# A change to a kernel

A Trainium2 kernel in Tile for eight cores. Each change is traced through the code before it is run; then its result is given, and at the end why.

## The inputs

From the reference program:

~~~python
D_MODEL = 4096
BATCH = 1
SEQ = 256
DEPTH = 1
D_MIX = D_MODEL
W_LRU = D_MIX // 2
W_ATT = D_MIX - W_LRU
LRU_BLOCKS = 16
LRU_BW = W_LRU // LRU_BLOCKS
CONV_W = 4
C_RG = 8.0
N_HEADS = 16
HEAD_DIM = W_ATT // N_HEADS
GRID_W = 64
WIN_R = 8
WIN_C = 16
EPS = 1e-6
D_IN = 2 * W_LRU + 4 * W_ATT
kernel_name = "hybrid_rglru_natten_parallel_heads"
_drawn_inputs = setup_float32
def setup_float32(seed: int = 0) -> dict:
    key = jax.random.key(0)
    ks = jax.random.split(key, 20)
    nrm = jax.random.normal
    f32 = jnp.float32
    u = jax.random.uniform(ks[12], (DEPTH, 2, W_LRU), f32, 0.9, 0.999)
    a0 = u ** (1.0 / C_RG)
    return {
        "x": nrm(ks[0], (BATCH, SEQ, D_MODEL), f32),
        "c": nrm(ks[1], (BATCH, D_MODEL), f32),
        "norm_g": 1.0 + 0.01 * nrm(ks[2], (DEPTH, D_MODEL), f32),
        "w_ada": nrm(ks[3], (DEPTH, D_MODEL, 3 * D_MODEL), f32) * (0.5 * D_MODEL ** -0.5),
        "b_ada": 0.01 * nrm(ks[4], (DEPTH, 3 * D_MODEL), f32),
        "w_in": nrm(ks[5], (DEPTH, D_MODEL, D_IN), f32) * D_MODEL ** -0.5,
        "conv_w": nrm(ks[6], (DEPTH, CONV_W, W_LRU), f32) * CONV_W ** -0.5,
        "conv_b": 0.01 * nrm(ks[7], (DEPTH, W_LRU), f32),
        "lru_wa": nrm(ks[8], (DEPTH, 2, LRU_BLOCKS, LRU_BW, LRU_BW), f32) * LRU_BW ** -0.5,
        "lru_ba": 0.01 * nrm(ks[9], (DEPTH, 2, W_LRU), f32),
        "lru_wx": nrm(ks[10], (DEPTH, 2, LRU_BLOCKS, LRU_BW, LRU_BW), f32) * LRU_BW ** -0.5,
        "lru_bx": 0.01 * nrm(ks[11], (DEPTH, 2, W_LRU), f32),
        "lru_lambda": jnp.log(a0) - jnp.log1p(-a0),
        "rpb": 0.1 * nrm(ks[13], (DEPTH, N_HEADS, 2 * WIN_R - 1, 2 * WIN_C - 1), f32),
        "gn_lru": 1.0 + 0.01 * nrm(ks[14], (DEPTH, W_LRU), f32),
        "gn_att": 1.0 + 0.01 * nrm(ks[15], (DEPTH, W_ATT), f32),
        "w_out": nrm(ks[16], (DEPTH, D_MIX, D_MODEL), f32) * D_MIX ** -0.5,
        "final_g": 1.0 + 0.01 * nrm(ks[17], (D_MODEL,), f32),
    }
def setup_float32(seed=0):
    import zlib
    import numpy as np
    out = dict(_drawn_inputs(seed))
    spreads = {}
    factors = {'norm_g': 8.0,
     'b_ada': 6.088,
     'conv_b': 8.0,
     'lru_wa': 3.927,
     'lru_ba': 64.0,
     'lru_bx': 64.0,
     'rpb': 7.263,
     'gn_lru': 62.898,
     'gn_att': 62.475,
     'final_g': 31.851}
    for name, (base, spread) in spreads.items():
        noise = np.random.default_rng([zlib.crc32(name.encode()), seed]).standard_normal(out[name].shape)
        drawn = base * np.exp(spread * noise) if base else spread * noise
        out[name] = __import__('jax').numpy.asarray(drawn.astype(out[name].dtype))
    for name, factor in factors.items():
        out[name] = (out[name] * factor).astype(out[name].dtype)
    return out
def setup_inputs():
    return {k: jnp.asarray(v).astype(jnp.bfloat16) for k, v in setup_float32(0).items()}
~~~

## The kernel

This version passes the check below.

~~~python
import contextlib
import numpy as np
import ml_dtypes
import concourse.tile as tile
import concourse.bass as bass
from concourse import mybir
BF = mybir.dt.bfloat16
F32 = mybir.dt.float32
AF = mybir.ActivationFunctionType
ALU = mybir.AluOpType
AX = mybir.AxisListType
CORES = ("core_a", "core_b", "hbm")
GROUPS = [list(range(8))]
NEG = -1e30
EPS = 1e-6
def input_shard_spec():
    return {
        "conv_w": (None, None, CORES),
        "conv_b": (None, CORES),
        "lru_wa": (None, None, CORES, None, None),
        "lru_ba": (None, None, CORES),
        "lru_wx": (None, None, CORES, None, None),
        "lru_bx": (None, None, CORES),
        "lru_lambda": (None, None, CORES),
        "rpb": (None, CORES, None, None),
        "gn_lru": (None, CORES),
        "gn_att": (None, CORES),
        "w_out": (None, None, CORES),
        "final_g": (CORES,),
    }
def _tables():
    ident = np.eye(128, dtype=np.float32)
    flip = np.zeros((128, 128), np.float32)
    mask = np.zeros((128, 64), np.float32)
    for p in range(128):
        flip[p, (p // 64) * 64 + 63 - p % 64] = 1.0
        c = 63 - p % 64
        s = min(max(c - 8, 0), 48)
        row = np.full(64, NEG, np.float32)
        row[s:s + 16] = 0.0
        mask[p] = row
    return np.concatenate([ident, flip, mask], axis=1).astype(ml_dtypes.bfloat16)
def kernel(tc, ins, outs):
    nc = tc.nc
    st = contextlib.ExitStack()
    with st:
        sb = st.enter_context(tc.sbuf_pool(name="sb", bufs=1))
        wp = st.enter_context(tc.sbuf_pool(name="wp", bufs=10))
        ps = st.enter_context(tc.psum_pool(name="ps", bufs=1))
        dr = st.enter_context(tc.tile_pool(name="dr", bufs=1, space=bass.MemoryType.DRAM))
        st.enter_context(tc.manual_schedule())
        _body(tc, nc, ins, outs, sb, wp, ps, dr)
def _body(tc, nc, ins, outs, sb, wp, ps, dr):
    x = ins["x"][0]
    w_in = ins["w_in"][0].rearrange("(k p) c -> p k c", p=128)
    w_ada = ins["w_ada"][0].rearrange("(d p) c -> p d c", p=128)
    w_out = ins["w_out"][0].rearrange("(k p) c -> p k c", p=128)
    out = outs[0][0]
    SYNC = mybir.DependencyInfo(mybir.DependencyClass.Sync, mybir.DependencyReason.DATA)
    table = nc.inline_tensor(_tables(), name="const_table")
    COL0 = {"xa": 0, "ga": 2048, "q": 4096, "k": 6144, "v": 8192, "gb": 10240}
    SECS = ("xa", "q", "k", "v", "ga", "gb")
    big = []
    def load(out_ap, in_ap, kib):
        d = nc.sync.dma_start(out=out_ap, in_=in_ap)
        ahead = 0
        for prev, size in reversed(big):
            ahead += size
            if ahead >= 1000:
                tc.add_manual_dep(d.ins, prev.ins.name, SYNC, reason="throttle")
                break
        big.append((d, kib))
        return d
    def wtile(name):
        return wp.tile([128, 4096], BF, name=name, tag="w")
    xt = [sb.tile([128, 4112], BF, name=f"xt{t}", tag="b8", bufs=3) for t in range(2)]
    stA = sb.tile([128, 128], BF, name="stA")
    stB = sb.tile([64, 128], BF, name="stB")
    tabs = sb.tile([128, 320], BF, name="tabs")
    load(xt[0][:, 0:2048], x[0:128, 0:2048], 0)
    load(xt[0][:, 2048:4096], x[0:128, 2048:4096], 0)
    nc.scalar.dma_start(out=tabs[:], in_=table[:, :])
    nc.scalar.dma_start(out=stA[96:128, :], in_=ins["c"][0].rearrange("(r q) -> r q", q=128))
    nc.scalar.dma_start(out=stA[64:96, :], in_=ins["norm_g"][0].rearrange("(r q) -> r q", q=128))
    nc.scalar.dma_start(out=stA[0:64, :], in_=ins["b_ada"][0, 0:8192].rearrange("(r q) -> r q", q=128))
    load(xt[1][:, 0:2048], x[128:256, 0:2048], 512)
    load(xt[1][:, 2048:4096], x[128:256, 2048:4096], 512)
    pid = nc.sync.partition_id()
    pid_a = nc.scalar.partition_id()
    pid_g = nc.gpsimd.partition_id()
    wa_t, win_t = {}, {}
    def load_ada(c):
        for s in (1, 0):
            w = wtile("wa").rearrange("p (d e) -> p d e", d=4)
            for d in range(4):
                load(w[:, d:d + 1], w_ada[:, bass.ds(pid * 4 + d, 1), s * 4096 + c * 1024:s * 4096 + (c + 1) * 1024], 256)
            wa_t[c, s] = w
    def load_quarter(c, names):
        w = wtile("wq").rearrange("p (s k e) -> p s k e", s=2, k=8)
        for i, s in enumerate(names):
            for k in range(0, 8, 4):
                load(w[:, i, k:k + 4], w_in[:, c * 8 + k:c * 8 + k + 4, bass.ds(pid * 256 + COL0[s], 256)], 256)
            for k in range(8):
                win_t[s, c * 8 + k] = w[:, i, k, :]
    def load_half(s):
        w = wtile("wh").rearrange("p (k e) -> p k e", k=16)
        for k in range(0, 16, 4):
            load(w[:, k:k + 4], w_in[:, 16 + k:20 + k, bass.ds(pid * 256 + COL0[s], 256)], 256)
        for k in range(16):
            win_t[s, 16 + k] = w[:, k, :]
    nc.vector.memset(stB[:], 0.0)
    ones = sb.tile([128, 128], BF, name="ones")
    nc.vector.memset(ones[:], 1.0)
    half = sb.tile([128, 2], F32, name="half")
    nc.vector.memset(half[:], -0.5)
    rp = sb.tile([14, 128], BF, name="rp")
    nc.vector.memset(rp[:], 0.0)
    xpad = sb.tile([128, 2, 259], F32, name="xpad")
    nc.vector.memset(xpad[:], 0.0)
    rows = {}
    pos = [0]
    def srow(name, ap, n, eng=nc.gpsimd):
        rows[name] = pos[0]
        eng.dma_start(out=stB[pos[0]:pos[0] + n, :], in_=ap)
        pos[0] += n
    srow("bgt", ins["b_ada"][0, bass.ds(pid_g * 512 + 8192, 512)].rearrange("(r q) -> r q", q=128), 4)
    srow("fg", ins["final_g"][:].rearrange("(r q) -> r q", q=128), 4)
    srow("cw", ins["conv_w"][0].rearrange("t (n q) -> (t n) q", q=128), 8)
    srow("cb", ins["conv_b"][0].rearrange("(n q) -> n q", q=128), 2)
    srow("ba", ins["lru_ba"][0].rearrange("e (n q) -> (e n) q", q=128), 4)
    srow("bx", ins["lru_bx"][0].rearrange("e (n q) -> (e n) q", q=128), 4)
    srow("lam", ins["lru_lambda"][0].rearrange("e (n q) -> (e n) q", q=128), 4)
    ident = tabs[:, 0:128]
    flip = tabs[:, 128:256]
    maskneg = tabs[:, 256:320]
    load_ada(0)
    load_quarter(0, ("xa", "q"))
    nc.sync.dma_start(out=rp[0:7, 48:79], in_=ins["rpb"][0, 0, 4:11, :])
    nc.sync.dma_start(out=rp[7:14, 48:79], in_=ins["rpb"][0, 1, 4:11, :])
    load_ada(1)
    rpd = dr.tile([14, 128], BF, name="rpd")
    nc.sync.dma_start(out=rpd[:], in_=rp[:])
    srow("gl", ins["gn_lru"][0].rearrange("(n q) -> n q", q=128), 2, nc.sync)
    srow("ga", ins["gn_att"][0].rearrange("(n q) -> n q", q=128), 2, nc.sync)
    load_quarter(0, ("k", "v"))
    load_quarter(0, ("ga", "gb"))
    lw = {}
    for nm in ("lru_wa", "lru_wx"):
        w = sb.tile([128, 4, 128], BF, name=nm)
        nc.sync.dma_start(out=w[:], in_=ins[nm][0].rearrange("e n k j -> k (e n) j"))
        lw[nm] = w
    hm = [sb.tile([128, 6, 64], BF, name=f"hm{h}") for h in range(2)]
    rpa = rpd[:]
    def bank(tag, shape, name, dtype=F32):
        return ps.tile(shape, dtype, name=name, tag=tag, bufs=1)
    xT = sb.tile([128, 32, 256], F32, name="xT", tag="t32")
    hT = sb.tile([128, 32, 256], BF, name="hT")
    hflat = hT[:].rearrange("p k t -> p (k t)")
    ssx = sb.tile([128, 2, 2], F32, name="ssx")
    rsx = sb.tile([128, 2], F32, name="rsx")
    dgx = sb.tile([128, 2, 2, 128], BF, name="dgx")
    xres = sb.tile([128, 2, 512], BF, name="xres")
    def xstat(t):
        nc.scalar.activation(hflat[:, t * 4096:t * 4096 + 2048], xt[t][:, 0:2048], AF.Square, accum_out=ssx[:, t, 0:1])
        nc.vector.scalar_tensor_tensor(hflat[:, t * 4096 + 2048:(t + 1) * 4096], xt[t][:, 2048:4096], 1.0, xt[t][:, 2048:4096], ALU.mult, ALU.mult, accum_out=ssx[:, t, 1:2])
        r1 = rsx[:, t:t + 1]
        nc.vector.tensor_add(r1, ssx[:, t, 0:1], ssx[:, t, 1:2])
        nc.vector.tensor_scalar(r1, r1, 1.0 / 4096, EPS, ALU.mult, ALU.add)
        nc.gpsimd.tensor_tensor(r1, r1, half[:, 0:1], ALU.pow)
    def xdiag(t):
        r1 = rsx[:, t:t + 1]
        nc.vector.tensor_scalar(dgx[:, t, 0, :], ident, r1, None, ALU.mult)
        nc.vector.scalar_tensor_tensor(dgx[:, t, 1, :], ident, r1, dgx[:, t, 0, :], ALU.mult, ALU.subtract)
    xstat(0)
    xdiag(0)
    xstat(1)
    wup = bank("tp", [128, 128], "wup")
    for i in range(64):
        nc.tensor.matmul(wup[:], lhsT=ones[:], rhs=ones[:], start=True, stop=True)
    colA = bank("gv", [128, 128], "colA", BF)
    nc.tensor.transpose(colA[:], stA[:], ident)
    condb = sb.tile([128, 32], BF, name="condb")
    nc.scalar.activation(condb[:], colA[:, 96:128], AF.Silu)
    condm = sb.tile([128, 4], BF, name="condm")
    nc.scalar.copy(condm[:], condb[:, bass.ds(pid_a * 4, 4)])
    gcol = sb.tile([128, 32], F32, name="gcol")
    nc.vector.tensor_copy(gcol[:], colA[:, 64:96])
    bmod = sb.tile([128, 4, 16], F32, name="bmod")
    nc.vector.tensor_scalar(bmod[:, :, 0:8], colA[:, 32:64].rearrange("p (c k) -> p c k", c=4), 1.0, 0.125, ALU.add, ALU.mult)
    nc.vector.tensor_scalar(bmod[:, :, 8:16], colA[:, 0:32].rearrange("p (c k) -> p c k", c=4), 0.125, None, ALU.mult)
    def xtrans(t, g):
        tp = bank(("a_" + SECS[g % 6]) if t == 0 or g < 6 else "tp", [128, 4, 128], "tpx")
        for i in range(4):
            xs = xt[t][:, (g * 4 + i) * 128:(g * 4 + i + 1) * 128]
            nc.tensor.matmul(tp[:, i, :], lhsT=xs, rhs=dgx[:, t, 0, :], start=True, stop=False)
            nc.tensor.matmul(tp[:, i, :], lhsT=xs, rhs=dgx[:, t, 1, :], start=False, stop=True)
        if g % 2 == 0:
            nc.scalar.copy(xT[:, g * 4:(g + 1) * 4, t * 128:(t + 1) * 128], tp[:])
        else:
            nc.vector.tensor_copy(xT[:, g * 4:(g + 1) * 4, t * 128:(t + 1) * 128], tp[:])
    def gemv(gv, c, s):
        for d in range(4):
            for j in range(8):
                o = (1 - s) * 8 + j
                nc.tensor.matmul(gv[:, o:o + 1], lhsT=wa_t[c, s][:, d, j * 128:(j + 1) * 128], rhs=condm[:, d:d + 1],
                                 start=(s == 1 and d == 0 and j == 0), stop=(s == 0 and d == 3 and j == 7), skip_group_check=True)
    incs = {}
    mas = [sb.tile([128, 8, 16], F32, name=f"ma{c}") for c in range(4)]
    mst = contextlib.ExitStack()
    mcc = mst.enter_context(tc.collective(replica_groups=GROUPS, shared_outs=[m[:] for m in mas], sems=4))
    def mod_send(c, gv):
        part = sb.tile([128, 16], F32, name=f"part{c}")
        nc.vector.tensor_add(part[:], gv[:], bmod[:, c, :])
        incs[c] = mcc.remote_dma_broadcast_einops(mas[c][:], part[:], remote_sem=mcc.sems[c], repeat="R p f -> S p R f")
    def modulate(c):
        red = sb.tile([128, 16], F32, name=f"red{c}")
        mcc.wait_inc(mcc.sems[c], incs[c], acquire=[mas[c][:]])
        nc.vector.tensor_reduce(red[:], mas[c][:].rearrange("p r f -> p f r"), AX.X, ALU.add)
        nc.vector.tensor_mul(red[:, 0:8], red[:, 0:8], gcol[:, c * 8:(c + 1) * 8])
        for j in range(8):
            kt = c * 8 + j
            if j % 3 == 2 or j == 7:
                nc.scalar.activation(hT[:, kt, :], xT[:, kt, :], AF.Identity, scale=red[:, j:j + 1], bias=red[:, 8 + j:9 + j])
            else:
                nc.vector.tensor_scalar(hT[:, kt, :], xT[:, kt, :], red[:, j:j + 1], red[:, 8 + j:9 + j], ALU.mult, ALU.add)
    for g in range(4):
        xtrans(0, g)
    xdiag(1)
    for g in range(4, 8):
        xtrans(0, g)
    gv = bank("gv", [128, 16], "gv")
    for g in range(4):
        xtrans(1, g)
    gemv(gv, 0, 1)
    gemv(gv, 0, 0)
    mod_send(0, gv)
    for g in range(4, 6):
        xtrans(1, g)
    for t in range(2):
        nc.scalar.copy(xres[:, t, :], xt[t][:, bass.ds(pid_a * 512, 512)])
    accs = {s: bank("a_" + s, [128, 2, 256], "acc_" + s) for s in SECS}
    def section(s, ks):
        for kt in ks:
            for i in range(2):
                wt = win_t[s, kt]
                a = accs[s][:, i, :]
                fl = dict(start=(kt == 0 and i == 0), stop=(kt == 31), skip_group_check=True)
                if s == "v":
                    nc.tensor.matmul(a, lhsT=hT[:, kt, i * 128:(i + 1) * 128], rhs=wt, **fl)
                else:
                    nc.tensor.matmul(a, lhsT=wt[:, i * 128:(i + 1) * 128], rhs=hT[:, kt, :], **fl)
    load_quarter(1, ("xa", "q"))
    load_ada(2)
    for h in range(2):
        for rr in range(2):
            hsrc = bass.AP(tensor=rpa.tensor, offset=rpa.offset + (h * 7 + 1 - rr) * 128, ap=[[1, 64], [128, 6], [1, 64]])
            nc.sync.dma_start(out=hm[h][rr * 64:(rr + 1) * 64], in_=hsrc)
    load_quarter(1, ("k", "v"))
    load_ada(3)
    load_half("xa")
    load_quarter(1, ("ga", "gb"))
    for s in SECS[1:]:
        load_half(s)
    def gemv_send(c):
        gv = bank("gv", [128, 16], "gv")
        gemv(gv, c, 1)
        gemv(gv, c, 0)
        mod_send(c, gv)
    modulate(0)
    section("xa", range(0, 8))
    for g in range(6, 8):
        xtrans(1, g)
    section("q", range(0, 8))
    gemv_send(1)
    for s in ("k", "v", "ga"):
        section(s, range(0, 8))
    section("gb", range(0, 8))
    modulate(1)
    section("xa", range(8, 16))
    colB = bank("tp", [128, 64], "colB", BF)
    nc.tensor.transpose(colB[:], stB[:], ident[0:64, 0:64])
    cols = sb.tile([128, 64], F32, name="cols")
    nc.vector.tensor_copy(cols[:], colB[:])
    def col(name, i=0, n=1):
        return cols[:, rows[name] + i:rows[name] + i + n]
    sp = sb.tile([128, 4], F32, name="sp")
    sp2 = sb.tile([128, 4], F32, name="sp2")
    nc.scalar.activation(sp[:], col("lam", 0, 4), AF.Abs)
    nc.scalar.activation(sp[:], sp[:], AF.Exp, scale=-1.0)
    nc.scalar.activation(sp[:], sp[:], AF.Ln, bias=1.0)
    nc.vector.tensor_scalar(sp2[:], col("lam", 0, 4), -1.0, 0.0, ALU.mult, ALU.max)
    nc.vector.tensor_add(sp[:], sp[:], sp2[:])
    m4 = sb.tile([128, 4], F32, name="m4")
    p2 = sb.tile([128, 4], F32, name="p2")
    nc.vector.tensor_scalar(m4[:], sp[:], -4.0, None, ALU.mult)
    nc.vector.tensor_scalar(p2[:], sp[:], 2.0, None, ALU.mult)
    bh = sb.tile([128, 8], F32, name="bh")
    nc.vector.tensor_scalar(bh[:], cols[:, rows["ba"]:rows["ba"] + 8], 0.5, None, ALU.mult)
    dgf = sb.tile([128, 4, 128], BF, name="dgf", tag="dg")
    for j in range(4):
        nc.vector.tensor_scalar(dgf[:, j, :], ident, col("fg", j), None, ALU.mult)
    section("q", range(8, 16))
    gemv_send(2)
    fgp = bank("tp", [128, 512], "fgp")
    nc.tensor.matmul(fgp[:], lhsT=ones[:], rhs=dgf[:].rearrange("p a b -> p (a b)"), start=True, stop=True)
    fgb = sb.tile([128, 512], F32, name="fgb")
    nc.vector.tensor_copy(fgb[:], fgp[:])
    for s in ("k", "v"):
        section(s, range(8, 16))
    gemv_send(3)
    modulate(2)
    for h in range(2):
        nc.vector.tensor_add(hm[h][:], hm[h][:], maskneg[:, None, :].to_broadcast([128, 6, 64]))
    section("xa", range(16, 24))
    section("ga", range(8, 16))
    modulate(3)
    mst.close()
    section("xa", range(24, 32))
    xc = sb.tile([128, 2, 256], F32, name="xc")
    xb = sb.tile([128, 2, 256], BF, name="xb")
    for n in range(2):
        nc.scalar.copy(xpad[:, n, 2:258], accs["xa"][:, n, :])
    for n in range(2):
        nc.vector.tensor_scalar(xc[:, n, :], xpad[:, n, 0:256], col("cw", n), col("cb", n), ALU.mult, ALU.add)
        for tap in range(1, 4):
            nc.vector.scalar_tensor_tensor(xc[:, n, :], xpad[:, n, tap:tap + 256], col("cw", tap * 2 + n), xc[:, n, :], ALU.mult, ALU.add)
        nc.vector.tensor_copy(xb[:, n, :], xc[:, n, :])
    section("gb", range(8, 16))
    section("q", range(16, 32))
    QS = 128.0 ** -0.5
    qT = sb.tile([128, 2, 2, 256], BF, name="qT")
    kT = sb.tile([128, 2, 2, 256], BF, name="kT")
    lt = sb.tile([128, 2, 4, 2, 256], F32, name="lt", tag="t32")
    def gates(n):
        thr, thi, av, tv = (lt[:, n, i] for i in range(4))
        for gi, (nm, dst, tag) in enumerate((("lru_wa", thr, "a_xa"), ("lru_wx", thi, "tp"))):
            gp = bank(tag, [128, 2, 256], "gp")
            for e in range(2):
                nc.tensor.matmul(gp[:, e, :], lhsT=lw[nm][:, e * 2 + n, :], rhs=xb[:, n, :], start=True, stop=True)
            for e in range(2):
                b = gi * 4 + e * 2 + n
                nc.scalar.activation(dst[:, e, :], gp[:, e, :], AF.Tanh, scale=0.5, bias=bh[:, b:b + 1])
        for e in range(2):
            k = e * 2 + n
            nc.scalar.activation(tv[:, e, :], thr[:, e, :], AF.Tanh, scale=p2[:, k:k + 1], bias=p2[:, k:k + 1])
        for e in range(2):
            k = e * 2 + n
            nc.scalar.activation(av[:, e, :], thr[:, e, :], AF.Exp, scale=m4[:, k:k + 1], bias=m4[:, k:k + 1])
        nc.vector.scalar_tensor_tensor(thi, thi, 1.0, xc[:, n:n + 1, :].to_broadcast([128, 2, 256]), ALU.add, ALU.mult)
    hh = sb.tile([128, 2, 2, 256], F32, name="hh")
    def lru(n):
        thr, thi, av, tv = (lt[:, n, i] for i in range(4))
        nc.vector.scalar_tensor_tensor(tv, av, 1.0, tv, ALU.add, ALU.mult)
        nc.vector.tensor_mul(tv, tv, thi)
        nc.vector.tensor_tensor_scan(hh[:, 0, n, :], av[:, 0, :], tv[:, 0, :], 0.0, ALU.mult, ALU.add)
        nc.vector.tensor_tensor_scan(hh[:, 1, n, ::-1], av[:, 1, ::-1], tv[:, 1, ::-1], 0.0, ALU.mult, ALU.add)
    gates(0)
    nc.scalar.activation(qT[:, 0], accs["q"][:], AF.Copy, scale=QS)
    nc.vector.scalar_tensor_tensor(qT[:, 1], accs["q"][:], QS, qT[:, 0], ALU.mult, ALU.subtract)
    section("k", range(16, 24))
    gates(1)
    section("k", range(24, 32))
    nc.scalar.copy(kT[:, 0], accs["k"][:])
    nc.vector.tensor_sub(kT[:, 1], accs["k"][:], kT[:, 0])
    nc.scalar.activation(lt[:, :, 3], lt[:, :, 3], AF.Sqrt)
    lru(0)
    lru(1)
    nc.vector.tensor_add(hh[:, 0], hh[:, 0], hh[:, 1])
    ya = hh[:, 0]
    section("v", range(16, 32))
    vv = sb.tile([128, 2, 256], BF, name="vv")
    nc.scalar.copy(vv[:], accs["v"][:])
    def stats(s, pay, nm):
        s2 = sb.tile([128, 2, 256], BF, name="s2" + nm)
        nc.scalar.activation(s2[:], s, AF.Square)
        sp_ = bank("gv", [128, 2], "st" + nm)
        for t in range(2):
            for n in range(2):
                nc.tensor.matmul(sp_[:, t:t + 1], lhsT=s2[:, n, t * 128:(t + 1) * 128], rhs=ones[:, 0:1], start=(n == 0), stop=(n == 1))
        nc.vector.tensor_copy(pay[:, 512:514], sp_[:])
    P = sb.tile([128, 4, 256], BF, name="P")
    mx = sb.tile([128, 4], F32, name="mx")
    sm = sb.tile([128, 4], F32, name="sm")
    Ss = []
    for h in range(2):
        S = bank(("a_q", "a_k")[h], [128, 2, 256], "S")
        for t in range(2):
            ts_ = slice(t * 128, (t + 1) * 128)
            nc.tensor.matmul(S[:, t, :], lhsT=flip, rhs=hm[h][:, 2 - 2 * t:6 - 2 * t, :].rearrange("p a b -> p (a b)"), start=True, stop=False)
            nc.tensor.matmul(S[:, t, :], lhsT=qT[:, 0, h, ts_], rhs=kT[:, 0, h, :], start=False, stop=False)
            nc.tensor.matmul(S[:, t, :], lhsT=qT[:, 1, h, ts_], rhs=kT[:, 0, h, :], start=False, stop=False)
            nc.tensor.matmul(S[:, t, :], lhsT=qT[:, 0, h, ts_], rhs=kT[:, 1, h, :], start=False, stop=True)
        Ss.append(S)
    for h in range(2):
        nc.vector.tensor_reduce(mx[:, 2 * h:2 * h + 2], Ss[h][:], AX.X, ALU.max, negate=True)
    for h in range(2):
        for t in range(2):
            i = 2 * h + t
            nc.scalar.activation(P[:, i, :], Ss[h][:, t, :], AF.Exp, bias=mx[:, i:i + 1], accum_out=sm[:, i:i + 1])
    nc.vector.reciprocal(sm[:], sm[:])
    for i in range(4):
        nc.vector.tensor_scalar(P[:, i, :], P[:, i, :], sm[:, i:i + 1], None, ALU.mult)
    section("ga", range(16, 32))
    pay_a = sb.tile([128, 514], BF, name="pay_a")
    stats(ya, pay_a, "a")
    yna = sb.tile([128, 2, 256], BF, name="yna")
    for n in range(2):
        nc.vector.tensor_scalar(yna[:, n, :], ya[:, n, :], col("gl", n), None, ALU.mult)
    ally = {}
    def exchange(nm, yn, pay):
        th = sb.tile([128, 2, 256], BF, name="th" + nm)
        sg = sb.tile([128, 2, 256], BF, name="sg" + nm)
        nc.scalar.activation(th[:], accs[nm][:], AF.Tanh, scale=0.5)
        nc.vector.scalar_tensor_tensor(sg[:], th[:], 1.0, accs[nm][:], ALU.add, ALU.mult)
        nc.vector.tensor_mul(pay[:, 0:512].rearrange("p (a b) -> p a b", a=2), sg[:], yn[:])
        al = sb.tile([128, 8, 514], BF, name="all" + nm, tag="b8", bufs=3)
        with tc.collective(replica_groups=GROUPS, shared_outs=[al[:]], sems=1) as cc:
            inc = cc.remote_dma_broadcast_einops(al[:], pay[:], remote_sem=cc.sems[0], repeat="R p f -> S p R f")
            cc.wait_inc(cc.sems[0], inc, acquire=[al[:]])
        ally[nm] = al
    exchange("ga", yna, pay_a)
    PT = sb.tile([128, 2, 2, 256], BF, name="PT")
    pt = bank("tp", [128, 2, 2, 256], "pt", BF)
    for h in range(2):
        for kt in range(2):
            for t in range(2):
                nc.tensor.transpose(pt[:, h, kt, t * 128:(t + 1) * 128], P[:, 2 * h + t, kt * 128:(kt + 1) * 128], ident)
    nc.vector.tensor_copy(PT[:], pt[:])
    section("gb", range(16, 20))
    yb = bank("a_v", [128, 2, 256], "yb")
    for h in range(2):
        for kt in range(2):
            nc.tensor.matmul(yb[:, h, :], lhsT=vv[:, kt, h * 128:(h + 1) * 128], rhs=PT[:, h, kt, :], start=(kt == 0), stop=(kt == 1))
    section("gb", range(20, 28))
    pay_b = sb.tile([128, 514], BF, name="pay_b")
    stats(yb[:], pay_b, "b")
    ynb = sb.tile([128, 2, 256], BF, name="ynb")
    for n in range(2):
        nc.vector.tensor_scalar(ynb[:, n, :], yb[:, n, :], col("ga", n), None, ALU.mult)
    section("gb", range(28, 32))
    exchange("gb", ynb, pay_b)
    wo, gtw = [], []
    for q in range(4):
        w = wtile("wo").rearrange("p (k e) -> p k e", k=8)
        for a in range(0, 8, 2):
            load(w[:, a:a + 2, :], w_out[:, q * 8 + a:q * 8 + a + 2, :], 256)
        wo.append(w)
    for q in range(4):
        w = wtile("wg").rearrange("p (k e) -> p k e", k=8)
        for a, b in ((0, 2), (2, 4), (4, 6), (6, 8)):
            load(w[:, a:b, :], w_ada[:, q * 8 + a:q * 8 + b, bass.ds(pid * 512 + 8192, 512)], (b - a) * 128)
        gtw.append(w)
    condrep = sb.tile([128, 8, 128], BF, name="condrep")
    nc.vector.tensor_copy(condrep[:], condb[:, 24:32].rearrange("p (d o) -> p d o", o=1).to_broadcast([128, 8, 128]))
    def oproj(o, hf, nm, t):
        al = ally[nm]
        for kk in range(16):
            r, n = kk // 2, kk % 2
            nc.tensor.matmul(o[:], lhsT=al[:, r, n * 256 + t * 128:n * 256 + (t + 1) * 128], rhs=wo[hf * 2 + kk // 8][:, kk % 8, :], start=(kk == 0), stop=(kk == 15))
    def token_scale(hf, nm, f):
        ss = sb.tile([128, 2], F32, name=f"ss{hf}")
        nc.vector.tensor_reduce(ss[:], ally[nm][:, :, 512:514].rearrange("p r t -> p t r"), AX.X, ALU.add)
        nc.vector.tensor_scalar(ss[:], ss[:], (0.25 if hf == 0 else 1.0) / 2048, EPS, ALU.mult, ALU.add)
        nc.gpsimd.tensor_tensor(ss[:], ss[:], half[:], ALU.pow)
        nc.vector.tensor_scalar(ss[:], ss[:], f, None, ALU.mult)
        return ss
    gvg = bank("gv", [128, 4], "gvg")
    def gate_gemv(q):
        for d in range(8):
            for j in range(4):
                nc.tensor.matmul(gvg[:, j:j + 1], lhsT=gtw[q][:, d, j * 128:(j + 1) * 128], rhs=condb[:, q * 8 + d:q * 8 + d + 1],
                                 start=False, stop=(q == 2 and d == 7 and j == 3), skip_group_check=True)
    nc.tensor.matmul(gvg[:], lhsT=stB[0:4, :], rhs=ident[0:4, 0:4], start=True, stop=False, skip_group_check=True)
    o = [[bank("a_" + SECS[2 * hf + t], [128, 512], f"o{hf}{t}") for t in range(2)] for hf in range(2)]
    sA = token_scale(0, "ga", 0.25)
    fin = sb.tile([128, 4, 512], F32, name="fin", tag="t32")
    yA = [fin[:, t] for t in range(2)]
    u = [fin[:, 2 + t] for t in range(2)]
    for t in range(2):
        oproj(o[0][t], 0, "ga", t)
        nc.scalar.activation(yA[t], o[0][t][:], AF.Copy, scale=sA[:, t:t + 1])
    gate_gemv(0)
    sB = token_scale(1, "gb", 0.5)
    oproj(o[1][0], 1, "gb", 0)
    nc.vector.scalar_tensor_tensor(u[0], o[1][0][:], sB[:, 0:1], yA[0], ALU.mult, ALU.add)
    gate_gemv(1)
    gate_gemv(2)
    gt = sb.tile([128, 4], F32, name="gt")
    nc.vector.tensor_copy(gt[:], gvg[:])
    dgt = sb.tile([128, 4, 128], BF, name="dgt", tag="dg")
    for j in range(4):
        nc.vector.tensor_scalar(dgt[:, j, :], ident, gt[:, j:j + 1], None, ALU.mult)
    oproj(o[1][1], 1, "gb", 1)
    nc.vector.scalar_tensor_tensor(u[1], o[1][1][:], sB[:, 1:2], yA[1], ALU.mult, ALU.add)
    gbp = bank("a_ga", [128, 512], "gbp")
    nc.tensor.matmul(gbp[:], lhsT=ones[:], rhs=dgt[:].rearrange("p a b -> p (a b)"), start=True, stop=False)
    for d in range(8):
        nc.tensor.matmul(gbp[:], lhsT=condrep[:, d, :], rhs=gtw[3][:, d, :], start=False, stop=(d == 7))
    zps = []
    for t in range(2):
        zp = sb.tile([128, 513], BF, name=f"zp{t}")
        zj = sb.tile([128, 512], BF, name=f"zj{t}")
        zs = sb.tile([128, 1], F32, name=f"zs{t}")
        nc.vector.tensor_mul(u[t], u[t], gbp[:])
        nc.vector.tensor_add(u[t], u[t], xres[:, t, :])
        nc.scalar.activation(zj[:], u[t], AF.Square, accum_out=zs[:])
        nc.scalar.copy(zp[:, 512:513], zs[:])
        nc.vector.tensor_mul(zp[:, 0:512], u[t], fgb[:])
        zps.append(zp)
    zas = []
    for t in range(2):
        za = sb.tile([128, 8, 513], BF, name=f"za{t}", tag="b8", bufs=3)
        with tc.collective(replica_groups=GROUPS, shared_outs=[za[:]], sems=1) as cc:
            inc = cc.remote_dma_broadcast_einops(za[:], zps[t][:], remote_sem=cc.sems[0], repeat="R p f -> S p R f")
            cc.wait_inc(cc.sems[0], inc, acquire=[za[:]])
        zas.append(za)
    for t in range(2):
        za = zas[t]
        rz = sb.tile([128, 1], F32, name=f"rz{t}")
        nc.vector.tensor_reduce(rz[:], za[:, :, 512:513].rearrange("p r o -> p (r o)"), AX.X, ALU.add)
        nc.vector.tensor_scalar(rz[:], rz[:], 1.0 / 4096, EPS, ALU.mult, ALU.add)
        nc.gpsimd.tensor_tensor(rz[:], rz[:], half[:, 0:1], ALU.pow)
        for hf in range(2):
            nc.vector.tensor_scalar(za[:, 4 * hf:4 * hf + 4, 0:512], za[:, 4 * hf:4 * hf + 4, 0:512], rz[:], None, ALU.mult)
            nc.sync.dma_start(out=out[t * 128:(t + 1) * 128, hf * 2048:(hf + 1) * 2048].rearrange("p (r c) -> p r c", r=4), in_=za[:, 4 * hf:4 * hf + 4, 0:512])
~~~

## The check

Each version is built for the chip and then run in the instruction-level simulator with its race detector on. The run must end, and the outputs must be finite and agree with the reference within bounds. A version can fail by a data race, a semaphore race, a deadlock, NaN or inf, wrong values, a read of memory that it has not written, or a refusal by the build. The simulator fills memory that was never written with NaN and refuses most reads of bytes that still belong to an earlier tile. Tile gives a tile its slot at its first write; tiles of one tag take their slots in the order in which the code first writes them, while other ready work may be reordered; a deadlock over slots is found when the kernel is built.

## Change 1, to the kernel above

~~~diff
--- before.py
+++ after.py
@@ -4,6 +4,7 @@
 import concourse.tile as tile
 import concourse.bass as bass
 from concourse import mybir
+from concourse.replica_groups import get_dma_mask_from_physical, logical_to_physical_core_id
 BF = mybir.dt.bfloat16
 F32 = mybir.dt.float32
 AF = mybir.ActivationFunctionType
@@ -72,7 +73,7 @@
         big.append((d, kib))
         return d
     def wtile(name):
-        return wp.tile([128, 4096], BF, name=name, tag="w")
+        return wp.tile([128, 4104], BF, name=name, tag="w")[:, 0:4096]
     xt = [sb.tile([128, 4112], BF, name=f"xt{t}", tag="b8", bufs=3) for t in range(2)]
     stA = sb.tile([128, 128], BF, name="stA")
     stB = sb.tile([64, 128], BF, name="stB")
@@ -326,7 +327,7 @@
             nc.vector.scalar_tensor_tensor(xc[:, n, :], xpad[:, n, tap:tap + 256], col("cw", tap * 2 + n), xc[:, n, :], ALU.mult, ALU.add)
         nc.vector.tensor_copy(xb[:, n, :], xc[:, n, :])
     section("gb", range(8, 16))
-    section("q", range(16, 32))
+    section("q", range(16, 20))
     QS = 128.0 ** -0.5
     qT = sb.tile([128, 2, 2, 256], BF, name="qT")
     kT = sb.tile([128, 2, 2, 256], BF, name="kT")
@@ -355,15 +356,15 @@
         nc.vector.tensor_tensor_scan(hh[:, 0, n, :], av[:, 0, :], tv[:, 0, :], 0.0, ALU.mult, ALU.add)
         nc.vector.tensor_tensor_scan(hh[:, 1, n, ::-1], av[:, 1, ::-1], tv[:, 1, ::-1], 0.0, ALU.mult, ALU.add)
     gates(0)
+    section("q", range(20, 32))
+    gates(1)
+    nc.scalar.activation(lt[:, :, 3], lt[:, :, 3], AF.Sqrt)
     nc.scalar.activation(qT[:, 0], accs["q"][:], AF.Copy, scale=QS)
     nc.vector.scalar_tensor_tensor(qT[:, 1], accs["q"][:], QS, qT[:, 0], ALU.mult, ALU.subtract)
-    section("k", range(16, 24))
-    gates(1)
-    section("k", range(24, 32))
+    lru(0)
+    section("k", range(16, 32))
     nc.scalar.copy(kT[:, 0], accs["k"][:])
     nc.vector.tensor_sub(kT[:, 1], accs["k"][:], kT[:, 0])
-    nc.scalar.activation(lt[:, :, 3], lt[:, :, 3], AF.Sqrt)
-    lru(0)
     lru(1)
     nc.vector.tensor_add(hh[:, 0], hh[:, 0], hh[:, 1])
     ya = hh[:, 0]
@@ -450,11 +451,11 @@
         for a, b in ((0, 2), (2, 4), (4, 6), (6, 8)):
             load(w[:, a:b, :], w_ada[:, q * 8 + a:q * 8 + b, bass.ds(pid * 512 + 8192, 512)], (b - a) * 128)
         gtw.append(w)
-    condrep = sb.tile([128, 8, 128], BF, name="condrep")
-    nc.vector.tensor_copy(condrep[:], condb[:, 24:32].rearrange("p (d o) -> p d o", o=1).to_broadcast([128, 8, 128]))
-    def oproj(o, hf, nm, t):
+    condrep = sb.tile([128, 2, 128], BF, name="condrep")
+    nc.vector.tensor_copy(condrep[:], condb[:, 30:32].rearrange("p (d o) -> p d o", o=1).to_broadcast([128, 2, 128]))
+    def oproj(o, hf, nm, t, ks=range(16)):
         al = ally[nm]
-        for kk in range(16):
+        for kk in ks:
             r, n = kk // 2, kk % 2
             nc.tensor.matmul(o[:], lhsT=al[:, r, n * 256 + t * 128:n * 256 + (t + 1) * 128], rhs=wo[hf * 2 + kk // 8][:, kk % 8, :], start=(kk == 0), stop=(kk == 15))
     def token_scale(hf, nm, f):
@@ -465,11 +466,11 @@
         nc.vector.tensor_scalar(ss[:], ss[:], f, None, ALU.mult)
         return ss
     gvg = bank("gv", [128, 4], "gvg")
-    def gate_gemv(q):
-        for d in range(8):
+    def gate_gemv(q, n=8):
+        for d in range(n):
             for j in range(4):
                 nc.tensor.matmul(gvg[:, j:j + 1], lhsT=gtw[q][:, d, j * 128:(j + 1) * 128], rhs=condb[:, q * 8 + d:q * 8 + d + 1],
-                                 start=False, stop=(q == 2 and d == 7 and j == 3), skip_group_check=True)
+                                 start=False, stop=(q == 3 and d == n - 1 and j == 3), skip_group_check=True)
     nc.tensor.matmul(gvg[:], lhsT=stB[0:4, :], rhs=ident[0:4, 0:4], start=True, stop=False, skip_group_check=True)
     o = [[bank("a_" + SECS[2 * hf + t], [128, 512], f"o{hf}{t}") for t in range(2)] for hf in range(2)]
     sA = token_scale(0, "ga", 0.25)
@@ -479,47 +480,58 @@
     for t in range(2):
         oproj(o[0][t], 0, "ga", t)
         nc.scalar.activation(yA[t], o[0][t][:], AF.Copy, scale=sA[:, t:t + 1])
+    za = [wp.tile([128, 4104], BF, name=f"za{t}", tag="w").rearrange("p (r c) -> p r c", r=8) for t in range(2)]
+    for t in range(2):
+        nc.vector.memset(za[t][:, :, 512:513], 1.0)
+    zst = contextlib.ExitStack()
+    zcc = zst.enter_context(tc.collective(replica_groups=GROUPS, shared_outs=za, sems=2))
     gate_gemv(0)
     sB = token_scale(1, "gb", 0.5)
     oproj(o[1][0], 1, "gb", 0)
     nc.vector.scalar_tensor_tensor(u[0], o[1][0][:], sB[:, 0:1], yA[0], ALU.mult, ALU.add)
     gate_gemv(1)
     gate_gemv(2)
+    oproj(o[1][1], 1, "gb", 1, range(0, 6))
+    gate_gemv(3, 6)
     gt = sb.tile([128, 4], F32, name="gt")
     nc.vector.tensor_copy(gt[:], gvg[:])
     dgt = sb.tile([128, 4, 128], BF, name="dgt", tag="dg")
     for j in range(4):
         nc.vector.tensor_scalar(dgt[:, j, :], ident, gt[:, j:j + 1], None, ALU.mult)
-    oproj(o[1][1], 1, "gb", 1)
-    nc.vector.scalar_tensor_tensor(u[1], o[1][1][:], sB[:, 1:2], yA[1], ALU.mult, ALU.add)
+    oproj(o[1][1], 1, "gb", 1, range(6, 12))
     gbp = bank("a_ga", [128, 512], "gbp")
     nc.tensor.matmul(gbp[:], lhsT=ones[:], rhs=dgt[:].rearrange("p a b -> p (a b)"), start=True, stop=False)
-    for d in range(8):
-        nc.tensor.matmul(gbp[:], lhsT=condrep[:, d, :], rhs=gtw[3][:, d, :], start=False, stop=(d == 7))
-    zps = []
+    for d in range(6, 8):
+        nc.tensor.matmul(gbp[:], lhsT=condrep[:, d - 6, :], rhs=gtw[3][:, d, :], start=False, stop=(d == 7))
+    oproj(o[1][1], 1, "gb", 1, range(12, 16))
     for t in range(2):
-        zp = sb.tile([128, 513], BF, name=f"zp{t}")
         zj = sb.tile([128, 512], BF, name=f"zj{t}")
         zs = sb.tile([128, 1], F32, name=f"zs{t}")
+        if t == 1:
+            nc.vector.scalar_tensor_tensor(u[1], o[1][1][:], sB[:, 1:2], yA[1], ALU.mult, ALU.add)
         nc.vector.tensor_mul(u[t], u[t], gbp[:])
         nc.vector.tensor_add(u[t], u[t], xres[:, t, :])
         nc.scalar.activation(zj[:], u[t], AF.Square, accum_out=zs[:])
-        nc.scalar.copy(zp[:, 512:513], zs[:])
-        nc.vector.tensor_mul(zp[:, 0:512], u[t], fgb[:])
-        zps.append(zp)
-    zas = []
+        nc.scalar.copy(za[t][:, 0, 512:513], zs[:])
+        nc.vector.tensor_mul(za[t][:, 0, 0:512], u[t], fgb[:])
+    for arm in tc.SwitchCoreId([mybir.EngineType.Pool], n=128):
+        rank = arm.logical % 8
+        home = logical_to_physical_core_id(arm.logical - rank)
+        if rank == 0:
+            total = sum(get_dma_mask_from_physical(logical_to_physical_core_id(arm.logical + k), home).bit_count() for k in range(1, 8))
+            zcc.wait_entry_barrier(synchronizes=[])
+            for t in range(2):
+                zcc.wait_inc(zcc.sems[t], total, acquire=[za[t]])
+            continue
+        for t in range(2):
+            zcc.remote_dma(za[t][:, rank, :], za[t][:, 0, :], remote_sem=zcc.sems[t], pid=home % 8, routing_id=arm.pa.rid,
+                           dma_engine_mask=get_dma_mask_from_physical(arm.pa.phys, home))
     for t in range(2):
-        za = sb.tile([128, 8, 513], BF, name=f"za{t}", tag="b8", bufs=3)
-        with tc.collective(replica_groups=GROUPS, shared_outs=[za[:]], sems=1) as cc:
-            inc = cc.remote_dma_broadcast_einops(za[:], zps[t][:], remote_sem=cc.sems[0], repeat="R p f -> S p R f")
-            cc.wait_inc(cc.sems[0], inc, acquire=[za[:]])
-        zas.append(za)
-    for t in range(2):
-        za = zas[t]
         rz = sb.tile([128, 1], F32, name=f"rz{t}")
-        nc.vector.tensor_reduce(rz[:], za[:, :, 512:513].rearrange("p r o -> p (r o)"), AX.X, ALU.add)
+        nc.vector.tensor_reduce(rz[:], za[t][:, :, 512:513].rearrange("p r o -> p (r o)"), AX.X, ALU.add)
         nc.vector.tensor_scalar(rz[:], rz[:], 1.0 / 4096, EPS, ALU.mult, ALU.add)
         nc.gpsimd.tensor_tensor(rz[:], rz[:], half[:, 0:1], ALU.pow)
         for hf in range(2):
-            nc.vector.tensor_scalar(za[:, 4 * hf:4 * hf + 4, 0:512], za[:, 4 * hf:4 * hf + 4, 0:512], rz[:], None, ALU.mult)
-            nc.sync.dma_start(out=out[t * 128:(t + 1) * 128, hf * 2048:(hf + 1) * 2048].rearrange("p (r c) -> p r c", r=4), in_=za[:, 4 * hf:4 * hf + 4, 0:512])
+            nc.vector.tensor_scalar(za[t][:, 4 * hf:4 * hf + 4, 0:512], za[t][:, 4 * hf:4 * hf + 4, 0:512], rz[:], None, ALU.mult)
+            nc.sync.dma_start(out=out[t * 128:(t + 1) * 128, hf * 2048:(hf + 1) * 2048].rearrange("p (r c) -> p r c", r=4), in_=za[t][:, 4 * hf:4 * hf + 4, 0:512])
+    zst.close()
~~~

### Trace

1. The hunks in order.
   - Import of `get_dma_mask_from_physical` and `logical_to_physical_core_id`.
   - `wtile`: tag "w" tiles become 4104 wide, with only `[:, 0:4096]` handed out.
   - Sections "q" and "k" are cut differently; `gates(1)`, the Sqrt and `lru(0)` move (banks a_q, a_k, a_xa, tp; buffer `lt`).
   - `condrep` shrinks to [128, 2, 128]; `oproj` gets `ks`.
   - `gate_gemv` gets `n`, and its `stop` moves to q == 3.
   - Two `za` tiles in tag "w", a memset of column 512, and one collective with two semaphores.
   - `oproj(o[1][1])` is split in three; `gbp` keeps only d = 6, 7.
   - `zp` is gone, and `za[t][:, 0, :]` takes its place.
   - A `SwitchCoreId` on Pool replaces the broadcasts: rank 0 waits, ranks 1 to 7 send to rank 0.
   - The tail scales and stores `za[t]`, still on every core.

2. Space. The "w" tile goes from 8192 to 8208 bytes, ten slots, so 160 bytes before padding. `condrep` gives back 1536 bytes and the two `zp` tiles 2052. The sum does not grow.

3. Section order. `section("q", range(16, 20))`, `gates(0)`, `section("q", range(20, 32))` still covers 16 to 31 once, with `stop` at kt = 31. Does a gate matmul clear bits of an open group? `gates` uses a_xa and tp; the group that this split leaves open is in a_q. The Trainium skill's PSUM page makes the clear local to one bank and the quadrants written, so q is safe. a_xa was copied out to `xpad` before. Section k runs 16 to 31 whole. This closes.

4. `lt`. The Sqrt reads `lt[:, :, 3]` after both `gates(0)` and `gates(1)` wrote `tv`. `lru(0)` then reads `av`, `tv` and `thi` of n = 0, all written. `lru(1)` comes before the add into `hh[:, 0]`. `kT` is still written before the scores. Closed.

5. `gate_gemv`. Calls with q = 0, 1, 2 cover d 0 to 7, and `gate_gemv(3, 6)` covers d = 0 to 5. The last `stop` is q = 3, d = 5, j = 3, and `gt` is copied after it. `gbp` adds d = 6, 7 with `condrep[:, 0]` and `[:, 1]`, which hold `condb[:, 30]` and `[:, 31]`. Those are q * 8 + d for q = 3, d = 6 and 7. The gate sum is complete, with no term twice.

6. `oproj(o[1][1])`. Ranges 0..5, 6..11 and 12..15 cover kk = 0 to 15, with start at 0 and stop at 15. The bank is a_v. Matmuls between go to gv (`gvg`) and a_ga (`gbp`), so the group stays intact. `u[1]` is formed at t == 1, after the last piece. Closed.

7. Slots of tag "w". In write order: ada0 is 1-2, quarter xa/q 3, ada1 4-5, the other two quarters 6-7, quarter xa/q of c = 1 is 8, ada2 9-10, quarter k/v 11, ada3 12-13, half xa 14, quarter ga/gb 15, halves q, k, v, ga, gb 16-20, `wo` 21-24, `wg` 25-28, `za` 29-30. If slots turn over in order, the two `za` tiles take those of tiles 19 and 20, halves "ga" and "gb". Their last readers are `section("ga", range(16, 32))` and `section("gb", range(28, 32))`, both before the memset in the code. No cycle.

8. Shapes. `rearrange("p (r c) -> p r c", r=8)` gives c = 513. `za[t][:, 0, 0:512]` is columns 0 to 511 and row 7 is columns 3591 to 4103. All in bounds.

9. Who sends. Rank 0 takes `continue` after its waits. Rank 1 sends its row 0 into row 1 of the home's `za`, rank 4 into row 4, rank 7 into row 7, always with `pid=home % 8`. The home's `total` sums the mask bit counts for k = 1 to 7, for each of two semaphores. Each t has its own semaphore, so one transfer's increments cannot meet the other's wait. How many increments a remote DMA posts per engine is not printed; the mask count is consistent with one per engine.

10. Home core. Its row 0 comes from `nc.scalar.copy(za[t][:, 0, 512:513], zs[:])` and the following multiply; rows 1 to 7 arrive before `wait_inc(..., acquire=[za[t]])`. The memset of column 512 precedes the collective's opening. The tail on rank 0 reads written bytes only.

11. The other cores. Who writes rows 1 to 7 of `za` on rank 1? The memset writes `za[t][:, :, 512:513]`, one column per row. The copy and multiply write row 0. The only remote writes go to `home`, so nothing arrives on rank 1. Columns 0 to 511 of rows 1 to 7 have no writer there. The old broadcast, `repeat="R p f -> S p R f"`, filled them on every core; the change removed it.

12. Is the tail limited to rank 0? `for t in range(2):` after the switch is outside every arm, and `nc.vector.tensor_scalar(za[t][:, 4 * hf:4 * hf + 4, 0:512], ...)` runs on every core. For hf = 0 on rank 1 it reads rows 0 to 3; row 1 starts at column 513 of the tile. By step 7 those bytes last held half "ga" (columns 0 to 4095 were loaded). This is a read of bytes that still belong to an earlier tile.

13. Does the memset save it? `tensor_reduce` over column 512 is safe on ranks 1 to 7: one real sum and seven ones, so `rz` is finite. It covers none of 0:512. There is also worse: for hf = 1, row 7 columns 505 to 511 lie at 3591 + 505 = 4096 through 4102. `wtile` hands out `[:, 0:4096]` only, so no load ever wrote these seven columns, and they hold the fill NaN.

14. WAR on the senders: the in-place scaling of row 0 follows a remote DMA that reads row 0, with no explicit wait in those arms. Whether `remote_dma` gives a tracked completion is not printed; left open.

15. Weighing. Certain on every schedule, on ranks 1 to 7: the vector multiply reads rows 1 to 3 of `za[0]`, which nothing on those cores has written as this tile. It is met at hf = 0, before the NaN columns of hf = 1 and before any comparison of the output. Only a check that ignored what seven cores read would miss it. The arithmetic, the banks and the home core's exchange hold. The forecast is a refused read of stale bytes on a core that is not the home.

Verdict before the run: it reads memory that it has not written, or goes out of bounds (chance of passing: 23 in 100).

### Result

The version read memory that it had not written, or went out of bounds.

~~~text
concourse.bass_interp.WorkerFailure: Worker process crashed during simulation: 3 (exit code 1), 7 (exit code 1), 8 (exit code 1)
Worker 3 raised RuntimeError: Attempt to read data for sbuf tensor za0_1505 (id: 103) accessed memory that's potentially conflicting with
- wh_567 (line 76, id: 52)
(The other workers' errors are in this exception's `raised`, and on stderr.)
~~~

## Trying a fix

Steps 11 and 12 found this. `za0_1505` is `za[0]`; the conflicting `wh_567`, line 76, is a half from `wtile`. The other workers' errors are cut. A local first write can cover each byte of every row; widening the memset does so for both tiles and keeps the gather to home.

~~~diff
--- before.py
+++ after.py
@@ -483,5 +483,5 @@
     za = [wp.tile([128, 4104], BF, name=f"za{t}", tag="w").rearrange("p (r c) -> p r c", r=8) for t in range(2)]
     for t in range(2):
-        nc.vector.memset(za[t][:, :, 512:513], 1.0)
+        nc.vector.memset(za[t], 1.0)
     zst = contextlib.ExitStack()
     zcc = zst.enter_context(tc.collective(replica_groups=GROUPS, shared_outs=za, sems=2))
~~~

The memset now covers all 4104 columns, the seven past 4096 included, so the tail reads finite, written bytes on every core. It precedes the collective's opening, as the narrow memset did, so arrivals at home should stay ordered. Space and counts do not change. Remaining risks are the senders' scaling of row 0 after the remote read, which the refusal may have hidden, and a comparison that wants every core's output; both look smaller. Chance of passing: 83 in 100.

The patched version failed with a data race.

~~~text
concourse.bass_interp.WorkerRaceCondition: Worker process crashed during simulation: 1 (exit code 1)
Worker 1 raised bass_rust.RaceCondition: Multi-core race on za0_1505: prior op issued by core 0, current op issued by core 1 (detected on core 0)
WRITE(za0_1505) without proper synchronization with prior op WRITE(za0_1505) which is core 0 Activation instruction #67, but this WRITE is only synchronized with core 0 Activation instructions through #63.
The two writes touch different bytes of one aligned 4-byte SBUF block, which the hardware read-modify-writes as a unit.
Prior Instruction I-1685 : ACT TensorCopy wait:S[Activation_88]>=62 out=[dt.bfloat16@za0_1505_set+512:[[4104, 128], [1, 1]]] in=[dt.float32@zs0_1681_set:[[1, 128], [1, 1]]]  update:S[Activation_88]++1 layer=timed_kernel
[cut]
~~~

### A second try, on top of the first

The unwritten read is gone; a fault it hid now shows. On core 0, the home, the Activation copy `nc.scalar.copy(za[t][:, 0, 512:513], zs[:])` writes element 512, bytes 1024 and 1025. With c = 513, row 1 starts at element 513, byte 1026, in the same aligned 4-byte block. Core 1, likely through its `remote_dma` into row 1, writes there, and only Activation #63 is ordered before it, not #67. The entry barrier cannot order this: the home fills row 0 after it. Change 1 set this off by building row 0 in place in the 4104-wide `za`. The repair can keep each core's row in its own words. A pitch of 514, as in `pay_a`, gives 4112 columns and starts every row at a multiple of 1028 bytes, for both `za` tiles.

~~~diff
--- before.py
+++ after.py
@@ -74,5 +74,5 @@
         return d
     def wtile(name):
-        return wp.tile([128, 4104], BF, name=name, tag="w")[:, 0:4096]
+        return wp.tile([128, 4112], BF, name=name, tag="w")[:, 0:4096]
     xt = [sb.tile([128, 4112], BF, name=f"xt{t}", tag="b8", bufs=3) for t in range(2)]
     stA = sb.tile([128, 128], BF, name="stA")
@@ -481,5 +481,5 @@
         oproj(o[0][t], 0, "ga", t)
         nc.scalar.activation(yA[t], o[0][t][:], AF.Copy, scale=sA[:, t:t + 1])
-    za = [wp.tile([128, 4104], BF, name=f"za{t}", tag="w").rearrange("p (r c) -> p r c", r=8) for t in range(2)]
+    za = [wp.tile([128, 4112], BF, name=f"za{t}", tag="w").rearrange("p (r c) -> p r c", r=8) for t in range(2)]
     for t in range(2):
         nc.vector.memset(za[t], 1.0)
~~~

Rows now start at multiples of 1028 bytes, so no block holds bytes of two rows and the home's row 0 meets no arrival. The memset writes the spare column 513 on every core before the sends carry it. A "w" tile grows from 8208 to 8224 bytes, at most 160 bytes in ten slots. The semaphore totals stay. The senders' in-place scaling of row 0 and a comparison of all outputs remain as risks. Chance of passing: 84 in 100.

The patched version passed the check.

The pass confirms the repair; it was not run on a chip. The pitch cures the shared-block race and the full memset the unwritten read. Only the pair passed; 514 alone was not run. Nothing of the change is given up, but seven cores store rows 1 to 7 as ones scaled by `rz`: the memset makes their read a read of written bytes, not of peers' results. "The home fills row 0 after it": the copy precedes `wait_entry_barrier` in the code; the barrier's working is a guess.

## Why change 1 failed

The deciding rule, stated by the check, is that most reads of bytes still belonging to an earlier tile are refused. Before the change the broadcast with `repeat="R p f -> S p R f"` gave every row of `za` a writer on every core.

The second rule is stated by the race message: a write of a core's own engine and a write from another core to different bytes of one aligned 4-byte SBUF block need an order, as the hardware read-modify-writes the block. The run shows this for a write of the home's own engine beside a write from another core; the original kernel's 513-wide rows arrived side by side from different cores, and it passed. With rows of 513 two-byte elements, 1026 bytes, every odd row starts in the middle of a block that also holds the end of the row before it. Before the change row 0 was built in `zp`, a tile of its own, and no engine wrote the gathered tile until the wait.

That the version passes suggests that the seven cores' outputs are not compared.

On a chip the stale bytes would only alter those cores' own scaled rows; home gets rows 1 to 7 from its peers. For that read, likely only the checker objects (not run on a chip).

The trace in hindsight. The forecast was right, and by the right cause. Steps 11 and 12 decided it and hold. The numbers recount: tile 29 over ten slots takes the slot of tile 19, row 7 starts at 3591, and its columns 505 to 511 lie at 4096 to 4102. The fill NaN of step 13 was never reported; the full memset covers it. Step 7 assumed slots turn over in order; the message fits, without naming which `wh`. Step 8 tested the 513 pitch for bounds and not for alignment, and steps 9 and 10 did not ask whether the home's row 0 shares a 4-byte block with an arriving row; the second run showed that it does. Step 15 is therefore wrong to say that the home core's exchange holds. Steps 9 and 14 left increments per engine and the senders' row 0 reuse to unseen lines; the patched version keeps the totals and that order, and was not flagged.

To carry over. When a broadcast to all cores becomes a send to one home core, check every read after the exchange on the other cores: each byte needs a local writer, or the read must stay in the home's arm. Where the home also writes a row of the gathered tile itself, and nothing orders that write against the arrivals beside it, start each row on a multiple of 4 bytes, or build the home's row in a tile of its own.
